# A change to a kernel

A Trainium2 kernel in Tile. Each change is traced through the code before it is run; then its result is given, and at the end why.

## The inputs

From the reference program:

~~~python
D_MODEL = 1024
BATCH = 1
SEQ = 1024
DEPTH = 2
N_META = 16
MIX_WIDTH = D_MODEL
DIFF_WIDTH = MIX_WIDTH // 2
FOX_WIDTH = MIX_WIDTH - DIFF_WIDTH
DIFF_QK_DIM = 64
DIFF_V_DIM = 2 * DIFF_QK_DIM
DIFF_HEADS = DIFF_WIDTH // DIFF_V_DIM
FOX_HEAD_DIM = 64
FOX_HEADS = FOX_WIDTH // FOX_HEAD_DIM
ROPE_THETA = 10000.0
Q_BLOCK = 128
NORM_EPS = 1e-6
SPLITS = (DIFF_HEADS * 2 * DIFF_QK_DIM, DIFF_HEADS * 2 * DIFF_QK_DIM, DIFF_WIDTH, DIFF_WIDTH,
          FOX_WIDTH, FOX_WIDTH, FOX_WIDTH, FOX_WIDTH, FOX_HEADS)
PROJ_WIDTH = sum(SPLITS)
kernel_name = 'hymba_diff_fox_hybrid'
_drawn_inputs = setup_inputs
def setup_inputs(seed: int = 0) -> dict:
    key = jax.random.key(seed)
    ks = jax.random.split(key, 14)
    f32 = jnp.float32
    x = jax.random.normal(ks[0], (BATCH, SEQ, D_MODEL), f32)
    meta_tokens = jax.random.normal(ks[1], (N_META, D_MODEL), f32)
    norm_g = 1.0 + 0.02 * jax.random.normal(ks[2], (DEPTH, D_MODEL), f32)
    w_in = jax.random.normal(ks[3], (DEPTH, D_MODEL, PROJ_WIDTH), f32) * D_MODEL ** -0.5
    b_forget = (jnp.linspace(1.0, 6.0, FOX_HEADS, dtype=f32)[None, :]
                + 0.1 * jax.random.normal(ks[4], (DEPTH, FOX_HEADS), f32))
    lam_q1 = 0.1 * jax.random.normal(ks[5], (DEPTH, DIFF_QK_DIM), f32)
    lam_k1 = 0.1 * jax.random.normal(ks[6], (DEPTH, DIFF_QK_DIM), f32)
    lam_q2 = 0.1 * jax.random.normal(ks[7], (DEPTH, DIFF_QK_DIM), f32)
    lam_k2 = 0.1 * jax.random.normal(ks[8], (DEPTH, DIFF_QK_DIM), f32)
    subln_g = 1.0 + 0.02 * jax.random.normal(ks[9], (DEPTH, DIFF_WIDTH), f32)
    w_out = jax.random.normal(ks[10], (DEPTH, MIX_WIDTH, D_MODEL), f32) * MIX_WIDTH ** -0.5
    final_g = 1.0 + 0.02 * jax.random.normal(ks[11], (D_MODEL,), f32)
    return {'x': x, 'meta_tokens': meta_tokens, 'norm_g': norm_g, 'w_in': w_in,
            'b_forget': b_forget, 'lam_q1': lam_q1, 'lam_k1': lam_k1, 'lam_q2': lam_q2,
            'lam_k2': lam_k2, 'subln_g': subln_g, 'w_out': w_out, 'final_g': final_g}
def setup_inputs(seed=0):
    import zlib
    import numpy as np
    out = dict(_drawn_inputs(seed))
    spreads = {}
    factors = {'norm_g': 2.963, 'subln_g': 6.469, 'final_g': 2.827}
    for name, (base, spread) in spreads.items():
        noise = np.random.default_rng([zlib.crc32(name.encode()), seed]).standard_normal(out[name].shape)
        drawn = base * np.exp(spread * noise) if base else spread * noise
        out[name] = __import__('jax').numpy.asarray(drawn.astype(out[name].dtype))
    for name, factor in factors.items():
        out[name] = (out[name] * factor).astype(out[name].dtype)
    return out
~~~

## The kernel

This version passes the check below.

~~~python
import math
from contextlib import ExitStack
import numpy as np
import concourse.bass as bass
import concourse.tile as tile
from concourse import mybir
from concourse.masks import make_identity
from concourse.mybir import AxisListType as AX
from concourse._compat import with_exitstack
F32 = mybir.dt.float32
F32R = mybir.dt.float32r
BF16 = mybir.dt.bfloat16
I32 = mybir.dt.int32
AF = mybir.ActivationFunctionType
ALU = mybir.AluOpType
P = 128
NM = 16
SEQ = 1024
L = NM + SEQ
D = 1024
KT = D // P
NB = SEQ // P
NEG = -1.0e30
EPS = 1e-6
DEPTH = 2
ST = 3
NE = 5
NES = 2
TLS = False
MW = 456
WRQ = 1
WRB = 3
PSB = (2, 3, 2, 1)
Z_AT = {0: [0], 1: [1], 2: [2], 3: [3], 7: [4, 5, 6, 7]}
def bcast_rows(ap, n):
    return bass.AP(tensor=ap.tensor, offset=ap.offset, ap=[[0, n]] + list(ap.ap))
@with_exitstack
def hybrid_kernel(ctx: ExitStack, tc: tile.TileContext, x, meta, norm_g, w_in, b_forget,
                  lam_q1, lam_k1, lam_q2, lam_k2, subln_g, w_out, final_g, cos_t, sin_t, out):
    nc = tc.nc
    PS = bass.MemoryType.PSUM
    x2 = x[0]
    out2 = out[0]
    const = ctx.enter_context(tc.tile_pool(name="const", bufs=1))
    wp = ctx.enter_context(tc.tile_pool(name="wp", bufs=3))
    vp = ctx.enter_context(tc.tile_pool(name="vp", bufs=2))
    stk = ctx.enter_context(tc.tile_pool(name="stk", bufs=2))
    big = ctx.enter_context(tc.tile_pool(name="big", bufs=4))
    ptp = ctx.enter_context(tc.tile_pool(name="ptp", bufs=2))
    sm = ctx.enter_context(tc.tile_pool(name="sm", bufs=6))
    dr = ctx.enter_context(tc.tile_pool(name="dr", bufs=1, space=bass.MemoryType.DRAM))
    ps_j = ctx.enter_context(tc.tile_pool(name="ps_j", bufs=PSB[0], space=PS))
    ps_s = ctx.enter_context(tc.tile_pool(name="ps_s", bufs=PSB[1], space=PS))
    ps_t = ctx.enter_context(tc.tile_pool(name="ps_t", bufs=PSB[2], space=PS))
    ps_o = ctx.enter_context(tc.tile_pool(name="ps_o", bufs=PSB[3], space=PS))
    def f32(ap):
        return ap.bitcast(F32) if ap.dtype == F32R else ap
    def dma(dst, src):
        nc.sync.dma_start(out=f32(dst), in_=f32(src))
    def pj(nm="pj"):
        return ps_j.tile([P, 512], F32, name=nm, tag="pj")
    def pss():
        return ps_s.tile([P, 512], F32, name="pss")
    def pt():
        return ps_t.tile([P, 512], F32, name="pt")
    def po():
        return ps_o.tile([P, 512], F32, name="po")
    def st(name):
        return big.tile([P, L], F32, name=name, tag="st", bufs=ST)
    def et(name, w=L):
        if w <= NM + 2 * P:
            return big.tile([P, NM + 2 * P], F32, name=name, tag="es", bufs=NES)
        return big.tile([P, L], F32, name=name, tag="e", bufs=NE)
    def q2t(name, dt=F32R):
        return big.tile([P, L], dt, name=name, tag="q2", bufs=2)
    ident = const.tile([P, P], F32, name="ident")
    make_identity(nc, ident)
    mask = const.tile([P, MW], BF16, name="mask")
    nc.gpsimd.memset(mask, 0.0)
    nc.gpsimd.affine_select(out=mask, in_=mask, compare_op=ALU.is_ge, fill=NEG, base=MW - P,
                            pattern=[[-1, MW]], channel_multiplier=1)
    onesr = const.tile([P, P], F32R, name="onesr")
    nc.vector.memset(onesr.bitcast(F32), 1.0)
    ones = onesr.bitcast(F32)
    rawm_d = const.tile([P, 96], F32, name="rawm_d")
    nc.vector.memset(rawm_d, 0.0)
    XTh = const.tile([P, KT, L], F32R, name="XTh")
    XTl = const.tile([P, KT, L], F32R, name="XTl")
    h1 = dr.tile([L, D], F32, name="h1")
    ms = [dr.tile([P, L], F32, name=f"ms{j}") for j in range(8)]
    augq = dr.tile([4, 8, L], F32, name="augq")
    augk = dr.tile([4, 8, L], F32, name="augk")
    fx = dr.tile([8, L], F32, name="fx")
    nlam = const.tile([P, DEPTH], F32, name="nlam")
    gsc = const.tile([P, DEPTH, 4], F32, name="gsc")
    bft = const.tile([8, DEPTH], F32, name="bft")
    lams = const.tile([P, 2, DEPTH], F32, name="lams")
    def setup_scalars():
        dma(bft, b_forget.rearrange("l h -> h l"))
        dma(gsc, subln_g.rearrange("l (h p) -> p l h", p=P))
        lamv = big.tile([P, 4, DEPTH, 64], F32, name="lamv", tag="st", bufs=ST)
        for i, v in enumerate((lam_q1, lam_k1, lam_q2, lam_k2)):
            dma(lamv[:, i], bcast_rows(v, P))
        lamp = big.tile([P, 2, DEPTH, 64], F32, name="lamp", tag="st", bufs=ST)
        nc.vector.tensor_tensor(out=lamp, in0=lamv[:, 0::2], in1=lamv[:, 1::2], op=ALU.mult)
        nc.vector.tensor_reduce(out=lams, in_=lamp, axis=AX.X, op=ALU.add)
        nc.scalar.activation(lams, lams, AF.Exp)
        nc.vector.tensor_tensor(out=nlam, in0=lams[:, 1], in1=lams[:, 0], op=ALU.subtract)
        for l in range(DEPTH):
            li = 0.8 - 0.6 * math.exp(-0.3 * l)
            nc.vector.tensor_scalar(out=nlam[:, l:l + 1], in0=nlam[:, l:l + 1], scalar1=-li, scalar2=None, op0=ALU.add)
            nc.vector.tensor_scalar(out=gsc[:, l], in0=gsc[:, l], scalar1=0.5 * (1.0 - li), scalar2=None, op0=ALU.mult)
        for name, val, dst in (("negrow", -1.0, augq[0:2]), ("onerow", 1.0, augk[2:4])):
            row = big.tile([8, L], F32, name=name, tag="st", bufs=ST)
            nc.gpsimd.memset(row, val)
            for r in range(2):
                dma(dst[r], row)
    def blk(b):
        return (0, NM) if b == 0 else (NM + P * (b - 1), P)
    def rsqrt(dst, v, n, m, tmp):
        iy = dst[:n, :m].bitcast(I32)
        nc.vector.tensor_scalar(out=iy, in0=v[:n, :m].bitcast(I32), scalar1=1, scalar2=None,
                                op0=ALU.logical_shift_right)
        nc.vector.tensor_scalar(out=iy, in0=iy, scalar1=-1.0, scalar2=1597463007.0, op0=ALU.mult, op1=ALU.add)
        for _ in range(3):
            nc.vector.scalar_tensor_tensor(out=tmp[:n, :m], in0=dst[:n, :m], scalar=-0.5, in1=dst[:n, :m],
                                           op0=ALU.mult, op1=ALU.mult)
            nc.vector.tensor_tensor(out=tmp[:n, :m], in0=tmp[:n, :m], in1=v[:n, :m], op=ALU.mult)
            nc.vector.scalar_tensor_tensor(out=dst[:n, :m], in0=tmp[:n, :m], scalar=1.5, in1=dst[:n, :m],
                                           op0=ALU.add, op1=ALU.mult)
    def rms_stats(hbs, junk):
        ss = sm.tile([P, 4, 4], F32, name="ss", tag="ss", bufs=2)
        m = len(hbs)
        rows = max(n for _, n in hbs)
        if any(n < rows for _, n in hbs):
            nc.vector.memset(ss[:, 0], 1.0)
        for c, (hb, n) in enumerate(hbs):
            nc.scalar.activation(junk[c][:n], hb[:n], AF.Square, accum_out=ss[:n, 0, c:c + 1])
        nc.vector.tensor_scalar(out=ss[:rows, 1, :m], in0=ss[:rows, 0, :m], scalar1=1.0 / D, scalar2=EPS,
                                op0=ALU.mult, op1=ALU.add)
        rsqrt(ss[:, 2], ss[:, 1], rows, m, ss[:, 3])
        return [ss[:, 2, c:c + 1] for c in range(m)]
    def rms_apply(hb, n, r, gb, dst, on_pool=False):
        if on_pool:
            nc.scalar.mul(dst[:n], hb[:n], r[:n])
            nc.gpsimd.tensor_tensor(out=dst[:n], in0=dst[:n], in1=gb[:n], op=ALU.mult)
        else:
            nc.vector.scalar_tensor_tensor(out=dst[:n], in0=hb[:n], scalar=r[:n], in1=gb[:n],
                                           op0=ALU.mult, op1=ALU.mult)
    def put_ut(b, u):
        t0, n = blk(b)
        for a in range(2):
            ps = pt()
            psv = ps[:, :4 * n].rearrange("p (k t) -> p k t", k=4)
            for k in range(4):
                nc.tensor.transpose(psv[:, k], u[:n, (4 * a + k) * P:(4 * a + k + 1) * P], ident[:n, :n])
            hv = XTh[:, 4 * a:4 * a + 4, t0:t0 + n]
            nc.scalar.copy(hv, psv)
            nc.vector.tensor_tensor(out=XTl[:, 4 * a:4 * a + 4, t0:t0 + n], in0=psv,
                                    in1=hv.bitcast(F32), op=ALU.subtract)
    def load_w(l, col):
        his, los = [], []
        for hf in range(4 // WRQ):
            raw = wp.tile([P, 2 * WRQ, P], F32, name="wraw", tag="wraw", bufs=WRB)
            kr = 256 * WRQ
            dma(raw, w_in[l, kr * hf:kr * hf + kr, col:col + P].rearrange("(k p) c -> p k c", p=P))
            for qt in range(WRQ):
                r = raw[:, 2 * qt:2 * qt + 2]
                hi = wp.tile([P, 2, P], F32R, name="whi", tag="whi", bufs=6)
                nc.gpsimd.tensor_scalar(out=hi, in0=r, scalar1=1.0, scalar2=1.0, op0=ALU.mult, op1=ALU.mult)
                lo = wp.tile([P, 2, P], F32R, name="wlo", tag="wlo", bufs=6)
                nc.gpsimd.tensor_tensor(out=lo, in0=r, in1=hi.bitcast(F32), op=ALU.subtract)
                his.append(hi)
                los.append(lo)
        return his, los
    CH_ALL = [(0, 348), (348, 346), (694, 346)]
    CH_REAL = [(NM, 342), (NM + 342, 342), (NM + 684, 340)]
    CH_BLK = [(0, NM + 2 * P), (NM + 2 * P, 3 * P), (NM + 5 * P, 3 * P)]
    late = []
    def run_late():
        while late:
            late.pop(0)()
    def proj(l, col, chunks, evac):
        his, los = load_w(l, col)
        for t0, n in chunks:
            ps = pj(f"pj_{l}_{col}")
            cnt = 0
            for k in range(KT):
                hi, lo = his[k // 2][:, k % 2, :], los[k // 2][:, k % 2, :]
                for w, xx in ((hi, XTh), (lo, XTh), (hi, XTl)):
                    nc.tensor.matmul(ps[:, :n], lhsT=w, rhs=xx[:, k, t0:t0 + n],
                                     start=(cnt == 0), stop=(cnt == 23))
                    cnt += 1
            run_late()
            evac(ps, t0, n)
            yield 24 * n / 2370.0
    def forget(l):
        raw = wp.tile([P, KT, 8], F32, name="wf", tag="wraw", bufs=WRB)
        dma(raw, w_in[l, :, 4096:4104].rearrange("(k p) c -> p k c", p=P))
        A, B = [], []
        for qt in range(4):
            a = wp.tile([P, 2, P], F32R, name="wfa", tag="whi", bufs=6)
            b = wp.tile([P, 2, P], F32R, name="wfb", tag="wlo", bufs=6)
            nc.gpsimd.memset(a.bitcast(F32), 0.0)
            nc.gpsimd.memset(b.bitcast(F32), 0.0)
            r = raw[:, 2 * qt:2 * qt + 2]
            nc.vector.tensor_copy(a[:, :, 0:8], r)
            nc.vector.tensor_tensor(out=a[:, :, 32:40], in0=r, in1=a[:, :, 0:8].bitcast(F32), op=ALU.subtract)
            nc.vector.tensor_copy(b[:, :, 32:40], r)
            A.append(a)
            B.append(b)
        for t0, n in CH_ALL:
            ps = pj()
            cnt = 0
            for kk in range(KT):
                for w, xx in ((A, XTh), (B, XTl)):
                    nc.tensor.matmul(ps[:, :n], lhsT=w[kk // 2][:, kk % 2, :], rhs=xx[:, kk, t0:t0 + n],
                                     start=(cnt == 0), stop=(cnt == 15))
                    cnt += 1
            e = big.tile([P, 384], F32, name="fe", tag="ck", bufs=2)
            nc.scalar.copy(e[0:8, :n], ps[32:40, :n])
            nc.vector.scalar_tensor_tensor(out=e[0:8, :n], in0=ps[0:8, :n], scalar=bft[:, l:l + 1],
                                           in1=e[0:8, :n], op0=ALU.add, op1=ALU.add)
            dma(fx[:, t0:t0 + n], e[0:8, :n])
            yield 16 * n / 2370.0
        NS = L // 16
        F = big.tile([P, NM + 2 * P], F32, name="fg", tag="es", bufs=NES)
        X, E, T, G = (F[:, i * NS:(i + 1) * NS] for i in range(4))
        off = F[:, 4 * NS:4 * NS + 1]
        tri = big.tile([P, NM + 2 * P], F32, name="tri", tag="es", bufs=NES)[:, 0:P]
        tri3 = tri.rearrange("p (a b) -> p a b", b=16)
        nc.gpsimd.memset(tri, 1.0)
        for base, pat, cm in ((-1, [[16, 8], [1, 16]], -1), (0, [[-16, 8], [0, 16]], 1), (15, [[16, 8], [0, 16]], -1)):
            nc.gpsimd.affine_select(out=tri3, in_=tri3, compare_op=ALU.is_ge, fill=0.0, base=base,
                                    pattern=pat, channel_multiplier=cm)
        dma(X, fx.rearrange("h (s j) -> (h s) j", j=NS))
        nc.scalar.activation(E, X, AF.Abs)
        nc.scalar.activation(E, E, AF.Exp, scale=-1.0)
        nc.vector.tensor_scalar(out=T, in0=E, scalar1=1.0, scalar2=None, op0=ALU.add)
        nc.scalar.activation(G, T, AF.Ln)
        nc.vector.tensor_scalar(out=T, in0=T, scalar1=-1.0, scalar2=None, op0=ALU.add)
        nc.vector.tensor_tensor(out=E, in0=E, in1=T, op=ALU.subtract)
        nc.scalar.activation(T, G, AF.Exp, scale=-1.0)
        nc.vector.tensor_tensor(out=E, in0=E, in1=T, op=ALU.mult)
        nc.vector.tensor_tensor(out=E, in0=E, in1=G, op=ALU.add)
        nc.vector.scalar_tensor_tensor(out=X, in0=X, scalar=0.0, in1=E, op0=ALU.min, op1=ALU.subtract)
        nc.vector.tensor_tensor_scan(out=G, data0=ones[:, 0:NS], data1=X, initial=0.0, op0=ALU.mult, op1=ALU.add)
        ps = pt()
        nc.tensor.matmul(ps[:, 0:1], lhsT=tri, rhs=G[:, NS - 1:NS], start=True, stop=True)
        nc.vector.tensor_copy(off, ps[:, 0:1])
        nc.vector.tensor_scalar(out=X, in0=G, scalar1=off, scalar2=None, op0=ALU.add)
        ch, cl = E.bitcast(F32R), T.bitcast(F32R)
        nc.vector.tensor_copy(ch, X)
        nc.vector.tensor_tensor(out=cl, in0=X, in1=ch.bitcast(F32), op=ALU.subtract)
        for dst, src in ((augq[2], ch), (augq[3], cl), (augk[0], ch), (augk[1], cl)):
            dma(dst.rearrange("h (s j) -> (h s) j", j=NS), src)
        yield 0.0
    class Unit:
        pass
    def unit_cols(j):
        base = (128 * j) if j < 4 else (2048 + 128 * (j - 4))
        return base, base + 512, base + 1024, base + 1536
    def unit_proj(l, j, U, tabs):
        diff = j < 4
        cq, ck, cv, _ = unit_cols(j)
        tq = 0 if l == 0 else NM
        ch_q = CH_ALL if l == 0 else CH_REAL
        U.diff, U.j, U.l, U.tq = diff, j, l, tq
        lowhalf, tophalf = slice(0, 64), slice(64, 128)
        halves = (lowhalf, tophalf)
        def project(col, chunks, t_lo, scale, split):
            if not diff:
                def ev(ps, t0, n):
                    split(ps, 0, scale, t0, n)
                yield from proj(l, col, chunks, ev)
                return
            raw = st("raw")
            def ev(ps, t0, n):
                nc.scalar.activation(raw[:, t0:t0 + n], ps[:, :n], AF.Copy, scale=scale)
            yield from proj(l, col, chunks, ev)
            sw = st("sw")
            for a, b in ((0, 32), (32, 0), (64, 96), (96, 64)):
                dma(sw[a:a + 32, t_lo:], raw[b:b + 32, t_lo:])
            nc.vector.tensor_tensor(out=raw[:, t_lo:], in0=raw[:, t_lo:], in1=tabs[0][:, t_lo:], op=ALU.mult)
            nc.gpsimd.tensor_tensor(out=sw[:, t_lo:], in0=sw[:, t_lo:], in1=tabs[1][:, t_lo:], op=ALU.mult)
            nc.vector.tensor_tensor(out=raw[:, t_lo:], in0=raw[:, t_lo:], in1=sw[:, t_lo:], op=ALU.add)
            split(raw, t_lo, 1.0, t_lo, L - t_lo)
        def sub(dst, src, scale, hi):
            if scale == 1.0:
                nc.vector.tensor_tensor(out=dst, in0=src, in1=hi.bitcast(F32), op=ALU.subtract)
            else:
                nc.vector.scalar_tensor_tensor(out=dst, in0=src, scalar=scale, in1=hi.bitcast(F32),
                                               op0=ALU.mult, op1=ALU.subtract)
        def hi_part(dst, src, scale):
            if scale == 1.0:
                nc.scalar.copy(dst, src)
            else:
                nc.scalar.activation(dst, src, AF.Copy, scale=scale)
        U.K1 = [stk.tile([P, L], F32R, name=f"k{m}") for m in range(2)]
        def split_k(src, c0, scale, t0, n):
            for m in range(2):
                x = src[halves[m], c0:c0 + n]
                hi = U.K1[m][halves[m], t0:t0 + n]
                hi_part(hi, x, scale)
                sub(U.K1[m][halves[1 - m], t0:t0 + n], x, scale, hi)
        yield from project(ck, CH_ALL, 0, 1.0, split_k)
        U.Qa = [stk.tile([P, L], F32R, name=f"qa{m}") for m in range(2)]
        ql = stk.tile([P, L], F32R, name="ql", tag="ql")
        def split_q(src, c0, scale, t0, n):
            for m in range(2):
                x = src[halves[m], c0:c0 + n]
                hi = U.Qa[m][halves[m], t0:t0 + n]
                hi_part(hi, x, scale)
                sub(ql[halves[m], t0:t0 + n], x, scale, hi)
        yield from project(cq, ch_q, tq, 0.125, split_q)
        for m in range(2):
            dma(U.Qa[m][halves[1 - m], tq:], U.Qa[m][halves[m], tq:])
        if diff:
            U.Qb = [ql[halves[m]] for m in range(2)]
            U.Kb = [U.K1[m][halves[m]] for m in range(2)]
        else:
            U.Qb, U.Kb = [], []
            for m in range(2):
                k2, q2 = q2t("k2"), st("q2").bitcast(F32R)
                dma(k2[0:64], U.K1[m][halves[m]])
                dma(k2[64:68], augk[:, 2 * (j - 4) + m])
                dma(q2[0:64, tq:], ql[halves[m], tq:])
                dma(q2[64:68, tq:], augq[:, 2 * (j - 4) + m, tq:])
                U.Qb.append(q2[0:68])
                U.Kb.append(k2[0:68])
        V = vp.tile([P, NB, 2, P], F32R, name="V")
        V4 = V.rearrange("p b a (c d) -> p b (a c) d", d=64)
        Vm = vp.tile([96, 2, P], F32R, name="Vm")
        def evv(ps, t0, n):
            vr = big.tile([P, 384], F32, name="vr", tag="ck", bufs=2)
            nc.scalar.activation(vr[:, :n], ps[:, :n], AF.Copy, scale=1.0 if diff else 0.5)
            late.append(lambda: transpose_v(vr, t0, n))
        def transpose_v(vr, t0, n):
            tok = t0
            if t0 == 0:
                rm3 = rawm_d.rearrange("p (r c) -> p r c", r=3)
                for r in ((0, 1, 2) if diff else (0, 1)):
                    nc.vector.tensor_copy(rm3[:, r, 0:NM], vr[:, 0:NM])
                ps = pj("vt")
                nc.tensor.transpose(ps[0:96, 0:P], rawm_d, ident)
                if diff:
                    nc.scalar.copy(Vm[:, 0, :], ps[0:96, 0:P])
                    nc.vector.tensor_tensor(out=Vm[32:64, 0, :], in0=ps[32:64, 0:P],
                                            in1=Vm[32:64, 0, :].bitcast(F32), op=ALU.subtract)
                else:
                    Vm4 = Vm.rearrange("p a (c d) -> p (a c) d", d=64)
                    src = ps[0:96, 0:P].rearrange("p (m d) -> p m d", m=2)
                    nc.scalar.copy(Vm4[:, 0::3, :], src)
                    nc.vector.tensor_tensor(out=Vm4[:, 1:3, :], in0=src, in1=Vm4[:, 0::3, :].bitcast(F32),
                                            op=ALU.subtract)
                tok = NM
            b0 = (tok - NM) // P
            nb = (t0 + n - tok) // P
            ps = pj("vt")
            for b in range(nb):
                o = tok + b * P - t0
                nc.tensor.transpose(ps[:, b * P:(b + 1) * P], vr[:, o:o + P], ident)
            if diff:
                hv, lv = V[:, b0:b0 + nb, 0, :], V[:, b0:b0 + nb, 1, :]
                src = ps[:, :nb * P].rearrange("p (b d) -> p b d", d=P)
            else:
                hv, lv = V4[:, b0:b0 + nb, 0::3, :], V4[:, b0:b0 + nb, 1:3, :]
                src = ps[:, :nb * P].rearrange("p (b m d) -> p b m d", m=2, d=64)
            nc.scalar.copy(hv, src)
            nc.vector.tensor_tensor(out=lv, in0=src, in1=hv.bitcast(F32), op=ALU.subtract)
        yield from proj(l, cv, CH_BLK, evv)
        U.V, U.Vm = V, Vm
        if j == 0 or j > 4:
            run_late()
    def unit_gate(l, U, from_dram):
        tq = U.tq
        cz = unit_cols(U.j)[3]
        if from_dram:
            OT = big.tile([P, L], F32, name="otl", tag="ot", bufs=2)
            dma(OT[:, tq:], ms[U.j][:, tq:])
        else:
            OT = U.OT
        def evz(ps, t0, n):
            gt = big.tile([P, 384], F32, name="gt", tag="ck", bufs=2)
            nc.scalar.activation(gt[:, :n], ps[:, :n], AF.Tanh, scale=0.5)
            nc.vector.scalar_tensor_tensor(out=gt[:, :n], in0=gt[:, :n], scalar=1.0,
                                           in1=ps[:, :n], op0=ALU.add, op1=ALU.mult)
            nc.vector.tensor_tensor(out=OT[:, t0:t0 + n], in0=OT[:, t0:t0 + n], in1=gt[:, :n], op=ALU.mult)
        yield from proj(l, cz, CH_ALL if l == 0 else CH_REAL, evz)
        dma(ms[U.j][:, tq:], OT[:, tq:])
    def scores(U, m, i):
        t = NM + P * i
        W = NM + P * (i + 1)
        if W <= 512:
            chs = [(0, W)]
        elif W <= 1024:
            chs = [(0, W // 2), (W // 2, W // 2)]
        else:
            chs = [(0, 348), (348, 346), (694, 346)]
        s = sm.tile([P, 8], F32, name="sst", tag="sst", bufs=8)
        E = et("E", W)
        nch = len(chs)
        pts = []
        for c, (c0, n) in enumerate(chs):
            ps = pss()
            nn = max(n, 256)
            nc.tensor.matmul(ps[:, :nn], lhsT=U.Qa[m][:, t:t + P], rhs=U.K1[m][:, c0:c0 + nn],
                             start=True, stop=False)
            nc.tensor.matmul(ps[:, :nn], lhsT=U.Qb[m][:, t:t + P], rhs=U.Kb[m][:, c0:c0 + nn],
                             start=False, stop=True)
            if c == nch - 1:
                nc.vector.tensor_tensor_reduce(out=E[:, c0:c0 + n], in0=ps[:, :n], in1=mask[:, MW - n:],
                                               scale=1.0, scalar=NEG, op0=ALU.add, op1=ALU.max,
                                               accum_out=s[:, c:c + 1])
                pts.append((E[:, c0:c0 + n], c0, n))
            else:
                nc.vector.tensor_reduce(out=s[:, c:c + 1], in_=ps[:, :n], axis=AX.X, op=ALU.max, negate=True)
                pts.append((ps[:, :n], c0, n))
        if nch == 1:
            nc.vector.tensor_scalar(out=s[:, 3:4], in0=s[:, 0:1], scalar1=-1.0, scalar2=None, op0=ALU.mult)
        else:
            if nch == 3:
                nc.vector.tensor_tensor(out=s[:, 0:1], in0=s[:, 0:1], in1=s[:, 1:2], op=ALU.min)
            nc.vector.scalar_tensor_tensor(out=s[:, 3:4], in0=s[:, nch - 1:nch], scalar=-1.0, in1=s[:, 0:1],
                                           op0=ALU.mult, op1=ALU.min)
        for c, (src, c0, n) in enumerate(pts):
            nc.scalar.activation(E[:, c0:c0 + n], src, AF.Exp, bias=s[:, 3:4], accum_out=s[:, 4 + c:5 + c])
        if nch > 1:
            nc.vector.tensor_reduce(out=s[:, 4:5], in_=s[:, 4:4 + nch], axis=AX.X, op=ALU.add)
        nc.vector.reciprocal(out=s[:, 7:8], in_=s[:, 4:5])
        return E, s[:, 7:8], W
    def probs(U, hd, i):
        if U.diff:
            E1, r1, W = scores(U, 0, i)
            E2, r2, _ = scores(U, 1, i)
            nc.vector.tensor_tensor(out=r2, in0=r2, in1=nlam[:, U.l:U.l + 1], op=ALU.mult)
            nc.gpsimd.tensor_scalar(out=E2[:, :W], in0=E2[:, :W], scalar1=r2, scalar2=1.0, op0=ALU.mult, op1=ALU.mult)
            nc.vector.scalar_tensor_tensor(out=E1[:, :W], in0=E1[:, :W], scalar=r1, in1=E2[:, :W],
                                           op0=ALU.mult, op1=ALU.add)
            return E1
        E, r, W = scores(U, hd, i)
        nc.gpsimd.tensor_scalar(out=E[:, :W], in0=E[:, :W], scalar1=r, scalar2=1.0, op0=ALU.mult, op1=ALU.mult)
        return E
    def finish_o(U, hd, ps, t0, n):
        OT = U.OT
        if U.diff:
            nc.scalar.copy(OT[:, t0:t0 + n], ps[:, :n])
            sq = ptp.tile([P, 256], F32, name="sq", tag="pm")
            nc.scalar.activation(sq[:, :n], ps[:, :n], AF.Square)
            pq = pt()
            nb = (n + P - 1) // P
            for b in range(nb):
                w = min(n, P)
                nc.tensor.matmul(pq[0:w, b:b + 1], lhsT=sq[:, P * b:P * b + w], rhs=ones[:, 0:1], start=True, stop=True)
            c0 = 0 if n < P else 1 + (t0 - NM) // P
            nc.vector.tensor_scalar(out=U.vr[0:w, 0, c0:c0 + nb], in0=pq[0:w, 0:nb], scalar1=1.0 / P, scalar2=EPS,
                                    op0=ALU.mult, op1=ALU.add)
        else:
            a = 64 * hd
            b = 64 - a
            tmp = ptp.tile([P, 256], F32, name="otmp", tag="pm")
            nc.scalar.copy(tmp[a:a + 64, :n], ps[b:b + 64, :n])
            nc.vector.tensor_tensor(out=OT[a:a + 64, t0:t0 + n], in0=ps[a:a + 64, :n], in1=tmp[a:a + 64, :n],
                                    op=ALU.add)
    def split_pt(ps, hi, lo):
        nc.scalar.copy(hi, ps)
        nc.vector.tensor_tensor(out=lo, in0=ps, in1=hi.bitcast(F32), op=ALU.subtract)
    def pv_meta(U, hd, o, pm, n, first, last):
        kk = 96 if U.diff else 64
        nc.tensor.matmul(o[:, :n], lhsT=U.Vm[0:kk, hd, :], rhs=pm[0:kk, :n], start=first, stop=last)
    def split_meta(U, ps, n):
        pm = ptp.tile([96, 256], F32R, name="pm")
        nc.scalar.copy(pm[0:32, :n], ps[0:32, :n])
        b = 32
        if U.diff:
            nc.scalar.copy(pm[32:64, :n], ps[0:32, :n])
            b = 64
        nc.vector.tensor_tensor(out=pm[b:b + 32, :n], in0=ps[0:32, :n], in1=pm[0:32, :n].bitcast(F32),
                                op=ALU.subtract)
        return pm
    def pv(U, hd, o, kb, hi, lo, last):
        if U.diff:
            nc.tensor.matmul(o[:, :256], lhsT=U.V[:, kb, 0, :], rhs=hi, start=False, stop=False)
            nc.tensor.matmul(o[:, :256], lhsT=U.V[:, kb, 1, :], rhs=hi, start=False, stop=False)
            nc.tensor.matmul(o[:, :256], lhsT=U.V[:, kb, 0, :], rhs=lo, start=False, stop=last)
        else:
            nc.tensor.matmul(o[:, :256], lhsT=U.V[:, kb, hd, :], rhs=hi, start=False, stop=False)
            nc.tensor.matmul(o[:, :256], lhsT=U.V[:, kb, hd, :], rhs=lo, start=False, stop=last)
    def attend_meta(U):
        s = sm.tile([P, 8], F32, name="sst", tag="sst", bufs=8)
        pm2 = sm.tile([16, 2, 32], F32, name="pm2", tag="pm2", bufs=1)
        nc.vector.memset(pm2, 0.0)
        for m in range(2):
            ps = pss()
            nc.tensor.matmul(ps[:, 0:NM], lhsT=U.Qa[m][:, 0:P], rhs=U.K1[m][:, 0:NM], start=True, stop=False)
            nc.tensor.matmul(ps[:, 0:NM], lhsT=U.Qb[m][:, 0:P], rhs=U.Kb[m][:, 0:NM], start=False, stop=True)
            e = pm2[:, m, 0:16]
            nc.vector.tensor_tensor(out=e, in0=ps[0:16, 0:NM], in1=mask[0:16, MW - P:MW - P + NM], op=ALU.add)
            nc.vector.tensor_reduce(out=s[0:16, m:m + 1], in_=e, axis=AX.X, op=ALU.max, negate=True)
            nc.scalar.activation(e, e, AF.Exp, bias=s[0:16, m:m + 1], accum_out=s[0:16, 2 + m:3 + m])
        nc.vector.reciprocal(out=s[0:16, 4:6], in_=s[0:16, 2:4])
        if U.diff:
            nc.vector.tensor_tensor(out=s[0:16, 5:6], in0=s[0:16, 5:6], in1=nlam[0:16, U.l:U.l + 1], op=ALU.mult)
        for m in range(2):
            nc.vector.tensor_scalar(out=pm2[:, m, 0:16], in0=pm2[:, m, 0:16], scalar1=s[0:16, 4 + m:5 + m],
                                    scalar2=None, op0=ALU.mult)
        if U.diff:
            nc.vector.tensor_tensor(out=pm2[:, 0, 0:16], in0=pm2[:, 0, 0:16], in1=pm2[:, 1, 0:16], op=ALU.add)
        for hd in range(1 if U.diff else 2):
            ps = pt()
            nc.tensor.transpose(ps[0:32, 0:16], pm2[:, hd], ident[0:16, 0:16])
            pm = split_meta(U, ps, 16)
            o = po()
            pv_meta(U, hd, o, pm, 16, True, True)
            finish_o(U, hd, o, 0, 16)
    def attend(U):
        U.OT = big.tile([P, L], F32, name="OT", tag="ot", bufs=2)
        if U.diff:
            U.vr = sm.tile([P, 3, 12], F32, name="vr_", tag="subn", bufs=2)
            if U.l == 0:
                nc.gpsimd.memset(U.vr, 1.0)
        if U.l == 0:
            attend_meta(U)
            yield 1.0
        nh = 1 if U.diff else 2
        for hd in range(nh):
            for c in range(4):
                P0 = probs(U, hd, 2 * c)
                yield (1 + U.diff) * (NM + P * (2 * c + 1)) * 2 / 2370.0
                P1 = probs(U, hd, 2 * c + 1)
                yield (1 + U.diff) * (NM + P * (2 * c + 2)) * 2 / 2370.0
                o = po()
                ps = pt()
                nc.tensor.transpose(ps[0:32, 0:P], P0[:, 0:32], ident)
                nc.tensor.transpose(ps[0:32, P:2 * P], P1[:, 0:32], ident)
                pm = split_meta(U, ps, 256)
                pv_meta(U, hd, o, pm, 256, True, False)
                for g in range(c):
                    ps = pt()
                    for a in range(2):
                        k0 = NM + (2 * g + a) * P
                        for b, PP in enumerate((P0, P1)):
                            nc.tensor.transpose(ps[:, (2 * a + b) * P:(2 * a + b + 1) * P], PP[:, k0:k0 + P], ident)
                    hi = ptp.tile([P, 512], F32R, name="pth", bufs=3)
                    lo = ptp.tile([P, 512], F32R, name="ptl", bufs=2)
                    split_pt(ps, hi, lo)
                    for a in range(2):
                        sl = slice(256 * a, 256 * a + 256)
                        pv(U, hd, o, 2 * g + a, hi[:, sl], lo[:, sl], False)
                    yield 1.2
                ps = pt()
                k0 = NM + 2 * c * P
                nc.tensor.transpose(ps[:, 0:P], P0[:, k0:k0 + P], ident)
                nc.tensor.transpose(ps[:, P:2 * P], P1[:, k0:k0 + P], ident)
                nc.tensor.transpose(ps[:, 2 * P:3 * P], P1[:, k0 + P:k0 + 2 * P], ident)
                hi = ptp.tile([P, 512], F32R, name="pth", bufs=3)
                lo = ptp.tile([P, 512], F32R, name="ptl", bufs=2)
                nc.gpsimd.memset(hi[:, 0:P].bitcast(F32), 0.0)
                nc.gpsimd.memset(lo[:, 0:P].bitcast(F32), 0.0)
                split_pt(ps[:, 0:3 * P], hi[:, P:4 * P], lo[:, P:4 * P])
                pv(U, hd, o, 2 * c, hi[:, P:3 * P], lo[:, P:3 * P], False)
                hv = hi.rearrange("p (a t) -> p a t", t=P)[:, 0::3, :]
                lv = lo.rearrange("p (a t) -> p a t", t=P)[:, 0::3, :]
                pv(U, hd, o, 2 * c + 1, hv, lv, True)
                finish_o(U, hd, o, NM + 256 * c, 256)
                yield 1.2
    def sub_norm(U):
        tq = U.tq
        OT = U.OT
        if U.l == 0:
            rsqrt(U.vr[:, 1], U.vr[:, 0], NM, 1, U.vr[:, 2])
        rsqrt(U.vr[:, 1, 1:9], U.vr[:, 0, 1:9], P, 8, U.vr[:, 2, 1:9])
        yh, yl = U.vr[:, 2].bitcast(F32R), U.vr[:, 0]
        c0 = 0 if U.l == 0 else 1
        nc.vector.tensor_copy(yh[:, c0:9], U.vr[:, 1, c0:9])
        nc.vector.tensor_tensor(out=yl[:, c0:9], in0=U.vr[:, 1, c0:9], in1=yh[:, c0:9].bitcast(F32), op=ALU.subtract)
        pieces = ([(0, NM, [0])] if U.l == 0 else []) + [(NM + 512 * h, 512, range(1 + 4 * h, 5 + 4 * h)) for h in range(2)]
        for t0, n, cols in pieces:
            dh = ptp.tile([P, 512], F32R, name="pth", bufs=3)
            dl = ptp.tile([P, 512], F32R, name="ptl", bufs=2)
            w = min(n, P)
            for y, dg in ((yh.bitcast(F32), dh), (yl, dl)):
                for i, c in enumerate(cols):
                    nc.vector.tensor_scalar(out=dg[:, i * P:i * P + w], in0=ident[:, 0:w], scalar1=y[:, c:c + 1],
                                            scalar2=None, op0=ALU.mult)
            ps = pt()
            nc.tensor.matmul(ps[:, :n], lhsT=onesr, rhs=dh[:, :n], start=True, stop=False)
            nc.tensor.matmul(ps[:, :n], lhsT=onesr, rhs=dl[:, :n], start=False, stop=True)
            nc.vector.scalar_tensor_tensor(out=OT[:, t0:t0 + n], in0=OT[:, t0:t0 + n],
                                           scalar=gsc[:, U.l, U.j:U.j + 1],
                                           in1=ps[:, :n], op0=ALU.mult, op1=ALU.mult)
    def drain(g):
        for _ in g:
            pass
    def weave(ga, gb, ta, tb):
        a = b = 0.0
        da = db = False
        while not (da and db):
            if not da and (db or a / ta <= b / tb):
                try:
                    a += next(ga)
                except StopIteration:
                    da = True
            else:
                try:
                    b += next(gb)
                except StopIteration:
                    db = True
    hbs = []
    gb = None
    for b in range(NB + 1):
        t0, n = blk(b)
        hb = (et if b % 2 else st)("hb")[:, :D]
        dma(hb[:n], meta if b == 0 else x2[P * (b - 1):P * b])
        hbs.append((hb, n))
        if b == 1:
            gb = big.tile([P, L], F32, name="gb", tag="ot", bufs=2)[:, :D]
            dma(gb, bcast_rows(norm_g[0], P))
    for grp in ((0, 1), (2, 3), (4, 5), (6, 7, 8)):
        us = [stk.tile([P, L], F32, name="u", tag=("k0", "k1", "qa0", "qa1")[b % 4])[:, :D] for b in grp]
        rs = rms_stats([hbs[b] for b in grp], us)
        for b, u, r in zip(grp, us, rs):
            rms_apply(*hbs[b], r, gb, u, on_pool=b in (3, 5, 7))
            put_ut(b, u)
    setup_scalars()
    for l in range(DEPTH):
        tabs = (q2t("cos", F32), q2t("sin", F32))
        dma(tabs[0], cos_t)
        dma(tabs[1], sin_t)
        units = [Unit() for _ in range(8)]
        tq = 0 if l == 0 else NM
        drain(unit_proj(l, 0, units[0], tabs))
        for j in range(8):
            drain(attend(units[j]))
            here = Z_AT.get(j, [])
            if j < 7:
                if j >= 4 and j not in here:
                    dma(ms[j][:, tq:], units[j].OT[:, tq:])
                drain(unit_proj(l, j + 1, units[j + 1], tabs))
            if j == 0:
                drain(forget(l))
            if j < 4:
                sub_norm(units[j])
                if j not in here:
                    dma(ms[j][:, tq:], units[j].OT[:, tq:])
            for jj in here:
                drain(unit_gate(l, units[jj], jj != j))
        run_late()
        tq = 0 if l == 0 else NM
        slots = [(t, stk) for _ in range(2) for t in ("k0", "k1", "qa0", "qa1", "ql")] + [("ot", big)] * 2 + [("e", big)] * 4
        nb_ = {"e": NE}
        wo = []
        for k in range(KT):
            pair = []
            for i in range(2):
                tg, pl = slots[2 * k + i]
                pair.append(pl.tile([P, L], F32R, name=f"wo_{tg}", tag=tg, bufs=nb_.get(tg, 2)))
            for hf in range(4 // WRQ):
                c = slice(256 * WRQ * hf, 256 * WRQ * hf + 256 * WRQ)
                raw = wp.tile([P, 256 * WRQ], F32, name="wor", tag="wraw", bufs=WRB)
                dma(raw, w_out[l, P * k:P * k + P, c])
                nc.scalar.copy(pair[0][:, c], raw)
                (nc.gpsimd if k % 2 else nc.vector).tensor_tensor(out=pair[1][:, c], in0=raw,
                                                                  in1=pair[0][:, c].bitcast(F32), op=ALU.subtract)
            wo.append(pair)
        for j in range(8):
            if j < 7:
                mt = st("mt")
                dma(mt[:, tq:], ms[j][:, tq:])
            else:
                mt = units[7].OT
            nc.scalar.copy(XTh[:, j, tq:], mt[:, tq:])
            nc.vector.tensor_tensor(out=XTl[:, j, tq:], in0=mt[:, tq:], in1=XTh[:, j, tq:].bitcast(F32),
                                    op=ALU.subtract)
        gb = et("gb")[:, :D]
        dma(gb, bcast_rows(norm_g[l + 1] if l + 1 < DEPTH else final_g, P))
        def out_mm(ps, b, hf, k):
            m0 = blk(b)[0]
            for i, (w, xx) in enumerate(((0, XTh), (1, XTh), (0, XTl))):
                nc.tensor.matmul(ps, lhsT=xx[:, k, m0:m0 + P], rhs=wo[k][w][:, 512 * hf:512 * hf + 512],
                                 start=(k == 0 and i == 0), stop=(k == KT - 1 and i == 2))
        def out_tail(b, pss_):
            t0, n = blk(b)
            hb = st("hb")[:, :D]
            if l == 0:
                dma(hb[:n], meta if b == 0 else x2[P * (b - 1):P * b])
            else:
                dma(hb[:n], h1[t0:t0 + n])
            for hf in range(2):
                c = slice(512 * hf, 512 * hf + 512)
                nc.vector.tensor_tensor(out=hb[:n, c], in0=pss_[hf][:n], in1=hb[:n, c], op=ALU.add)
            if l == 0 and b > 0:
                dma(h1[t0:t0 + n], hb[:n])
            u = st("u")[:, :D]
            r, = rms_stats([(hb, n)], [u])
            rms_apply(hb, n, r, gb, u)
            if l == 0:
                return lambda: put_ut(b, u)
            dma(out2[P * (b - 1):P * b], u)
            return lambda: None
        blocks = list(range(NB + 1)) if l == 0 else list(range(1, NB + 1))
        first, rest = blocks[:3], blocks[3:]
        acc = {}
        for b, mk in zip(first, ((pj, pj), (pss, pss), (pss, po))):
            acc[b] = [mk[0](), mk[1]()]
        for k in range(KT):
            for b in first:
                for hf in range(2):
                    out_mm(acc[b][hf], b, hf, k)
        todo = [out_tail(b, acc[b]) for b in first]
        for b in rest:
            ps2 = [pj(), pss()]
            for hf in range(2):
                for k in range(KT):
                    out_mm(ps2[hf], b, hf, k)
            for f in todo:
                f()
            todo = [out_tail(b, ps2)]
        for f in todo:
            f()
_INS = ['x', 'meta_tokens', 'norm_g', 'w_in', 'b_forget', 'lam_q1', 'lam_k1', 'lam_q2', 'lam_k2',
        'subln_g', 'w_out', 'final_g']
_OUTS = [((1, SEQ, D), 'float32')]
def rope_tables():
    half = 32
    inv = (np.float32(10000.0) ** (-np.arange(half, dtype=np.float32) / np.float32(half))).astype(np.float32)
    ang = (np.arange(L, dtype=np.float32)[:, None] * inv[None, :]).astype(np.float32).astype(np.float64)
    cos = np.cos(ang).astype(np.float32).T
    sin = np.sin(ang).astype(np.float32).T
    return (np.ascontiguousarray(np.concatenate([cos, cos, cos, cos])),
            np.ascontiguousarray(np.concatenate([-sin, sin, -sin, sin])))
def kernel(**inputs):
    import concourse.bacc as _bacc
    from concourse.bass_utils import run_bass_kernel_spmd as _run
    nc = _bacc.Bacc("TRN2", target_bir_lowering=False, num_devices=1)
    arrays, args = {}, []
    named = [(n, np.ascontiguousarray(inputs[n])) for n in _INS]
    cos, sin = rope_tables()
    named += [("rope_cos", cos), ("rope_sin", sin)]
    for name, a in named:
        arrays[f"in_{name}_dram"] = a
        args.append(nc.dram_tensor(f"in_{name}_dram", a.shape, mybir.dt.from_np(a.dtype), kind="ExternalInput").ap())
    for i, (shape, dtype) in enumerate(_OUTS):
        dt = mybir.dt.from_np(np.dtype(dtype))
        args.append(nc.dram_tensor(f"out_{i}_dram", shape, dt, kind="ExternalOutput").ap())
    with tile.TileContext(nc, schedule_with_timeline_sim=TLS) as tc:
        hybrid_kernel(tc, *args)
    r = _run(nc, [arrays], core_ids=[0])
    return r.results[0]["out_0_dram"]
~~~

## The check

Each version is built for the chip and then run in the instruction-level simulator with its race detector on. The run must end, and the outputs must be finite and agree with the reference within bounds. A version can fail by a data race, a semaphore race, a deadlock, NaN or inf, wrong values, a read of memory that it has not written, or a refusal by the build. The simulator fills memory that was never written with NaN and refuses most reads of bytes that still belong to an earlier tile. Tile gives a tile its slot at its first write; tiles of one tag take their slots in the order in which the code first writes them, while other ready work may be reordered; a deadlock over slots is found when the kernel is built. The race detector takes semaphore waits and drains, with what follows from them, as order. Queue order serves between TensorE's matmuls and transposes, except in the row-tile case below; on another engine it does not order a compute instruction's write after an earlier compute instruction's read, whatever the distance. It also counts as data races, when nothing orders them, two engines on one PSUM bank and 32-partition quadrant, reads included; two matmuls from different row tiles of one tiling mode into one bank and quadrant; and two Pool instructions in which different Q7 cores both read or both write the same 16 partitions, the cores being counted from each operand's start partition. A wait on an engine's compute instruction covers its earlier compute instructions. Most reads of SBUF or PSUM bytes last written under another tensor's name are refused, padding included.

## Change 1, to the kernel above

~~~diff
--- before.py
+++ after.py
@@ -28,9 +28,10 @@
 NES = 2
 TLS = False
 MW = 456
+AHEAD = 1
 WRQ = 1
 WRB = 3
-PSB = (2, 3, 2, 1)
+PSB = (2, 4, 1, 1)
 Z_AT = {0: [0], 1: [1], 2: [2], 3: [3], 7: [4, 5, 6, 7]}
 def bcast_rows(ap, n):
     return bass.AP(tensor=ap.tensor, offset=ap.offset, ap=[[0, n]] + list(ap.ap))
@@ -530,12 +531,13 @@
                 P1 = probs(U, hd, 2 * c + 1)
                 yield (1 + U.diff) * (NM + P * (2 * c + 2)) * 2 / 2370.0
                 o = po()
-                ps = pt()
-                nc.tensor.transpose(ps[0:32, 0:P], P0[:, 0:32], ident)
-                nc.tensor.transpose(ps[0:32, P:2 * P], P1[:, 0:32], ident)
-                pm = split_meta(U, ps, 256)
-                pv_meta(U, hd, o, pm, 256, True, False)
-                for g in range(c):
+                def meta_keys():
+                    ps = pt()
+                    nc.tensor.transpose(ps[0:32, 0:P], P0[:, 0:32], ident)
+                    nc.tensor.transpose(ps[0:32, P:2 * P], P1[:, 0:32], ident)
+                    pm = split_meta(U, ps, 256)
+                    return lambda: pv_meta(U, hd, o, pm, 256, True, False)
+                def full(g):
                     ps = pt()
                     for a in range(2):
                         k0 = NM + (2 * g + a) * P
@@ -544,24 +546,36 @@
                     hi = ptp.tile([P, 512], F32R, name="pth", bufs=3)
                     lo = ptp.tile([P, 512], F32R, name="ptl", bufs=2)
                     split_pt(ps, hi, lo)
-                    for a in range(2):
-                        sl = slice(256 * a, 256 * a + 256)
-                        pv(U, hd, o, 2 * g + a, hi[:, sl], lo[:, sl], False)
+                    def use():
+                        for a in range(2):
+                            sl = slice(256 * a, 256 * a + 256)
+                            pv(U, hd, o, 2 * g + a, hi[:, sl], lo[:, sl], False)
+                    return use
+                def diagonal():
+                    ps = pt()
+                    k0 = NM + 2 * c * P
+                    nc.tensor.transpose(ps[:, 0:P], P0[:, k0:k0 + P], ident)
+                    nc.tensor.transpose(ps[:, P:2 * P], P1[:, k0:k0 + P], ident)
+                    nc.tensor.transpose(ps[:, 2 * P:3 * P], P1[:, k0 + P:k0 + 2 * P], ident)
+                    hi = ptp.tile([P, 512], F32R, name="pth", bufs=3)
+                    lo = ptp.tile([P, 512], F32R, name="ptl", bufs=2)
+                    nc.gpsimd.memset(hi[:, 0:P].bitcast(F32), 0.0)
+                    nc.gpsimd.memset(lo[:, 0:P].bitcast(F32), 0.0)
+                    split_pt(ps[:, 0:3 * P], hi[:, P:4 * P], lo[:, P:4 * P])
+                    def use():
+                        pv(U, hd, o, 2 * c, hi[:, P:3 * P], lo[:, P:3 * P], False)
+                        hv = hi.rearrange("p (a t) -> p a t", t=P)[:, 0::3, :]
+                        lv = lo.rearrange("p (a t) -> p a t", t=P)[:, 0::3, :]
+                        pv(U, hd, o, 2 * c + 1, hv, lv, True)
+                    return use
+                todo = []
+                for step in [meta_keys] + [lambda g=g: full(g) for g in range(c)] + [diagonal]:
+                    todo.append(step())
+                    if len(todo) > AHEAD:
+                        todo.pop(0)()
                     yield 1.2
-                ps = pt()
-                k0 = NM + 2 * c * P
-                nc.tensor.transpose(ps[:, 0:P], P0[:, k0:k0 + P], ident)
-                nc.tensor.transpose(ps[:, P:2 * P], P1[:, k0:k0 + P], ident)
-                nc.tensor.transpose(ps[:, 2 * P:3 * P], P1[:, k0 + P:k0 + 2 * P], ident)
-                hi = ptp.tile([P, 512], F32R, name="pth", bufs=3)
-                lo = ptp.tile([P, 512], F32R, name="ptl", bufs=2)
-                nc.gpsimd.memset(hi[:, 0:P].bitcast(F32), 0.0)
-                nc.gpsimd.memset(lo[:, 0:P].bitcast(F32), 0.0)
-                split_pt(ps[:, 0:3 * P], hi[:, P:4 * P], lo[:, P:4 * P])
-                pv(U, hd, o, 2 * c, hi[:, P:3 * P], lo[:, P:3 * P], False)
-                hv = hi.rearrange("p (a t) -> p a t", t=P)[:, 0::3, :]
-                lv = lo.rearrange("p (a t) -> p a t", t=P)[:, 0::3, :]
-                pv(U, hd, o, 2 * c + 1, hv, lv, True)
+                for f in todo:
+                    f()
                 finish_o(U, hd, o, NM + 256 * c, 256)
                 yield 1.2
     def sub_norm(U):
@@ -701,7 +715,7 @@
         blocks = list(range(NB + 1)) if l == 0 else list(range(1, NB + 1))
         first, rest = blocks[:3], blocks[3:]
         acc = {}
-        for b, mk in zip(first, ((pj, pj), (pss, pss), (pss, po))):
+        for b, mk in zip(first, ((pj, pj), (pss, pss), (pt, pt))):
             acc[b] = [mk[0](), mk[1]()]
         for k in range(KT):
             for b in first:
~~~

### Trace

1. The diff, hunk by hunk.
   - `AHEAD = 1` is a new Python constant. `PSB` goes from `(2, 3, 2, 1)` to `(2, 4, 1, 1)`: ps_j keeps 2 banks, ps_s gets 4, ps_t drops from 2 to 1, ps_o keeps 1.
   - In `attend`, the meta transposes, the full-block transposes and the diagonal become closures `meta_keys`, `full(g)` and `diagonal`. Each returns a later "use". Tags touched: pt, pm, pth, ptl, and `o` in ps_o.
   - The new loop calls each step and runs the oldest use when `len(todo) > AHEAD`; the leftover uses run before `finish_o`.
   - In the output projection, the third early block takes `(pt, pt)` in place of `(pss, po)`.

2. PSUM space. 2+4+1+1 = 8 tiles of [128, 512] fp32, 2048 bytes per partition each. The Trainium skill's PSUM page gives 8 banks of 2 KiB, so the total fits exactly.

3. Closures and accumulation order. For c=0 the steps are meta, diagonal: `todo` is [meta], then [meta, diag] pops meta, and diag runs after the loop. For c=1: meta; full(0) then the meta use; diagonal then the use of full(0); then the diagonal use. For c=3: meta, full 0, 1, 2, diagonal, each use one step late. `pv_meta(U, hd, o, pm, 256, True, False)` is always the first matmul into `o`, and `pv(U, hd, o, 2 * c + 1, hv, lv, True)` the last. `lambda g=g: full(g)` binds g; hi, lo and pm are locals of their calls; o, P0, P1 and c do not change before the uses run. The sums are the same.

4. Slots of ptl (2) and pth (3) at c=3. lo0 and lo1 take the two slots. The use of full(0) is emitted in the step of full(1), so lo2 in the next step waits only for matmuls already emitted. The diagonal's lo waits for the use of full(1), emitted in the step of full(2). pth has one slot more. The pm tag holds pm and then sq or otmp, two slots. These tags close.

5. Row tiles into `o`. At c=0 `pv_meta` is now directly followed by `pv`. For the fox heads its K is 64 starting at partition 0, and for the diff heads 96 starting at 0; the `pv` operands use 128 rows from 0. None of these is a second row tile of one tiling mode, so queue order on TensorE serves.

6. The output projection. `acc[2] = [pt(), pt()]` with one slot. Can the second tile ever be written? Its first matmul at k=0 waits for release of the first, whose last reader is `nc.vector.tensor_tensor(out=hb[:n, c], in0=pss_[hf][:n], ...)` with hf=0. The matmuls of the first for k=1..7 do not depend on the second tile, and other ready work may be reordered past it. That add also needs hb of block 2. The st order is hb0, u0, hb1, u1, hb2, u2 in 3 slots: u1 takes a slot when hb0 is released by `rms_apply`, and hb2 takes hb1's after its own. Neither needs pt. Then the second pt tile is written, hf=1 is added, and only then do the `put_ut` tiles of todo come. u2 waits for u0, released by `put_ut(0)`, whose pt tile follows the second accumulator's release. This place is serial, not cyclic.

7. The single pt slot against the E slots in `attend`, diff unit j=0, c=0. `et` gives tag "es" when `w <= NM + 2 * P` = 272, with `bufs=NES` = 2. For i=0, W = 16+128 = 144; for i=1, W = 272. So all four E tiles of this pair are "es": E1(0), E2(0), E1(1), E2(1), first written in that order by `tensor_tensor_reduce(out=E[:, c0:c0 + n], ...)` since nch is 1.

8. Who frees them? E2(0) is last read by the `scalar_tensor_tensor` that makes P0 in E1(0); after it, E1(1) takes that slot. E2(1) then needs E1(0), which is P0, to be released. P1 is E1(1) after it adds in E2(1), so P1 is not finished before E2(1) has a slot.

9. P0's readers at c=0, where there is no `full` step: `nc.tensor.transpose(ps[0:32, 0:P], P0[:, 0:32], ident)` in `meta_keys`, and `nc.tensor.transpose(ps[:, 0:P], P0[:, k0:k0 + P], ident)` with k0 = 16 in `diagonal`. They write two different pt tiles. In the earlier version ps_t had 2 slots: both transposes of P0 could be reordered ahead of P1's, P0 was released, and E2(1) got its slot. That is how two es slots suffice there.

10. With one pt slot, does the same way out exist? The meta pt tile takes the slot at its first write, the transpose of P0. Its release needs all its accessors, including `nc.tensor.transpose(ps[0:32, P:2 * P], P1[:, 0:32], ident)` and the reads in `split_meta`. That transpose needs P1. The diagonal's pt tile cannot get the slot before that release, and the first writes of tag pt keep code order, so it cannot go before the meta tile either.

11. The cycle: E2(1) waits for release of P0; P0 waits for the diagonal's transpose; the diagonal's pt tile waits for the meta pt tile; the meta tile waits for P1; P1 waits for E2(1). Could another order break it? E2(1) has no third es slot. The four pss slots hold scores only, and the score addition writes E before anything else happens to it. All diagonal accesses to P0 go through `pt()`. The deferred uses play no part, since the transposes stand in the same order whatever `AHEAD` is. Nothing breaks it.

12. Other places. The fox units have one E per i, so P0 and P1 at c=0 need just two es slots and no cycle arises. For diff c≥1 the tiles are wider than 272 and use tag "e" with NE = 5; E1(2), E2(2), E1(3), E2(3) fit. `attend_meta` uses one pt tile at a time and no es tile.

13. Weighing. The pipelining in `attend` keeps values and order, and the paired pt accumulators only serialise. The drop of ps_t to one bank closes a wait cycle with the two es slots at the first diff unit's c=0. It holds on every schedule, it comes in layer 0 before anything later in the kernel, and slot deadlocks are found when the kernel is built. The forecast is a deadlock.

Verdict before the run: it deadlocks (chance of passing: 4 in 100).

### Result

The version deadlocked.

~~~text
DeadlockException: Deadlock detected!
Tile vr__2939 (needed by I-2940, InstMemset from kernel.py::522) is waiting for a slot of tag 'subn' of pool 'sm' (bufs=2); all of that tag's slots are held by vr__1904, vr__748.
Tile pm2_2942 (needed by I-2943, InstMemset from kernel.py::493) is waiting for a slot of tag 'pm2' (without tag= or offset=, a tile's tag is its name) of pool 'sm' (bufs=1); all of that tag's slots are held by pm2_1907.
Tile E_815 (needed by I-819, InstCustomDveAnt from kernel.py::413) is waiting for a slot of tag 'es' of pool 'big' (bufs=2); all of that tag's slots are held by E_785, E_806.
Tile pt_834 (needed by I-835, InstMatmult from kernel.py::557) is waiting for a slot of tag 'pt' (without tag= or offset=, a tile's tag is its name) of pool 'ps_t' (bufs=1); all of that tag's slots are held by pt_827.
Tile pss_885 (needed by I-886, InstMatmult from kernel.py::408) is waiting for a slot of tag 'pss' (without tag= or offset=, a tile's tag is its name) of pool 'ps_s' (bufs=4); all of that tag's slots are held by pss_816, pss_860, pss_869, pss_881.
Tile gt_1898 (needed by I-1899, InstActivation from kernel.py::386) is waiting for a slot of tag 'ck' of pool 'big' (bufs=2); all of that tag's slots are held by gt_1840, gt_1869.
Tile k0_2398 (needed by I-2511, InstTensorCopy from kernel.py::297) is waiting for a slot of tag 'k0' (without tag= or offset=, a tile's tag is its name) of pool 'stk' (bufs=2); all of that tag's slots are held by k0_1242, k0_379.
Tile k1_2399 (needed by I-2513, InstTensorCopy from kernel.py::297) is waiting for a slot of tag 'k1' (without tag= or offset=, a tile's tag is its name) of pool 'stk' (bufs=2); all of that tag's slots are held by k1_1243, k1_380.
[cut]
~~~

## Trying a fix

Step 11 found this cycle: E_815 is E2(1), E_785 is P0, E_806 is E1(1), and pt_834, the diagonal tile, waits for pt_827, the meta tile. The `pss` pool offers the diagonal a bank at c=0; the `(pt, pt)` pair, also exceeding one slot, moves there too.

~~~diff
--- before.py
+++ after.py
@@ -553,5 +553,5 @@
                     return use
                 def diagonal():
-                    ps = pt()
+                    ps = pss() if c == 0 else pt()
                     k0 = NM + 2 * c * P
                     nc.tensor.transpose(ps[:, 0:P], P0[:, k0:k0 + P], ident)
@@ -716,5 +716,5 @@
         first, rest = blocks[:3], blocks[3:]
         acc = {}
-        for b, mk in zip(first, ((pj, pj), (pss, pss), (pt, pt))):
+        for b, mk in zip(first, ((pj, pj), (pss, pss), (pss, pss))):
             acc[b] = [mk[0](), mk[1]()]
         for k in range(KT):
~~~

At c=0 the diagonal tile is the fifth `pss` tile; it needs only the first score tile's release, so P0 is transposed and freed before P1 exists. E2(1) then gets its slot. Pool sizes stay at eight banks, SBUF is unchanged, and the early accumulators take exactly four `pss` slots. The risk left is a wait or race that the early deadlock hid; deferred uses keep the accumulation order, so a pass is likely. Chance of passing: 88 in 100.

The patched version passed the check.

The run confirms that the two lines together remove the deadlock with `PSB` and `AHEAD` kept; neither was run alone, and the patched version was not run on a chip. The patch cures the fault; at c=0 the diagonal takes a score bank, and the third early block gives up `(pt, pt)`. The forecast's "it needs only the first score tile's release" covers the slot alone: the transposes need P0 too, and freeing P0 also needs the transpose in `meta_keys`. Its "fifth `pss` tile" counts one pair of a diff unit; for a fox head at c=0 the diagonal tile comes third, after two score tiles.

## Why change 1 failed

The deciding rule is Tile's slot rule, as the check states it: a tile gets its slot at its first write, and tiles of one tag keep the code's order of first writes. Before the change ps_t had two slots, so both transposes of P0 could go ahead of P1's, and two "es" slots sufficed. `PSB = (2, 4, 1, 1)` took that way out; the patch restores it through ps_s.

On a chip. The build stops while the instructions are being ordered, so no program exists and nothing reaches a chip.

The trace in hindsight. Steps 7 to 11 decided it, and they hold: four es tiles on two slots, P0 held for `diagonal`, and one pt slot held by the meta tile until P1 exists. The failing run shows that the order Tile tried does not escape with one pt slot; that no other order does rests on the argument of steps 10 and 11. Step 6 closed the pair of accumulators from `(pt, pt)` on one slot as serial by argument. The build stopped, and the patched version takes `(pss, pss)` there, so no run tested that place with one slot.

To carry over. When a pool loses a slot, find each tile that must be read into two tiles of that pool before a later producer can get its own slot. If the first of the two cannot be released until that producer has run, let both be live at once, take one of them from another pool, or give the producer's tag one more slot. Count this for each tag the code can choose: here it failed at c=0 of a diff unit, where four E tiles share two "es" slots.
